# Early loading of the last expert's two down-projection blocks, with their own weight slots, activation buffer and PSUM banks

A Trainium2 kernel in raw Bass, reviewed for correctness before it was run.

## The reference

~~~python
import math
import jax, jax.numpy as jnp
from jax import lax
import numpy as np
D_MODEL = 1024
BATCH = 1
SEQ = 128
DEPTH = 2
DEC_BATCH = 1
DEC_SEQ = 512
PAST_LEN = 128
GRID_W = 64
N_HEADS = 8
HEAD_DIM = 64
W_ATT = N_HEADS * HEAD_DIM
NA_ROWS = 8
NA_COLS = 16
NA_SPAN = 2 * NA_COLS
ROPE_BASE = 10000.0
Q_BLOCK = 128
W_CONV = 512
CONV_K = 31
W_POOL = 512
POOL_WINDOWS = (2, 4, 8, 16)
POOL_GROUP = W_POOL // len(POOL_WINDOWS)
W_SGU = 512
SGU_GROUPS = 4
SGU_GROUP_W = W_SGU // SGU_GROUPS
SGU_CHUNK = 128
N_BRANCH = 4
BRANCH_W = 512
N_EXPERTS = 16
EC_CAPACITY = 2
D_EXPERT = 1024
EPS = 1e-6
NEG_INF = -1e30
IN_SIZES = (W_ATT, W_ATT, W_ATT, 2 * W_CONV, W_POOL, W_SGU, W_SGU, N_BRANCH * D_MODEL)
D_IN = sum(IN_SIZES)
IN_SPLITS = tuple(int(s) for s in np.cumsum(IN_SIZES)[:-1])
kernel_name = "hybrid_diffusion_parallel_mixer_step"
def rmsnorm(x, g):
    xf = x.astype(jnp.float32)
    y = xf * lax.rsqrt(jnp.mean(xf * xf, axis=-1, keepdims=True) + EPS)
    return (y * g.astype(jnp.float32)).astype(x.dtype)
def layernorm(x, g, b):
    xf = x.astype(jnp.float32)
    mu = jnp.mean(xf, axis=-1, keepdims=True)
    var = jnp.mean(jnp.square(xf - mu), axis=-1, keepdims=True)
    y = (xf - mu) * lax.rsqrt(var + EPS)
    return (y * g.astype(jnp.float32) + b.astype(jnp.float32)).astype(x.dtype)
def modulate(h, shift, scale):
    return h * (1 + scale[:, None, :]) + shift[:, None, :]
def adaln(cond, w, b):
    return jax.nn.silu(cond) @ w + b
def axial_rope(x):
    L = x.shape[1]
    t = np.arange(L)
    half = HEAD_DIM // 2
    nf = half // 2
    inv = (1.0 / (ROPE_BASE ** (np.arange(nf) / nf))).astype(np.float32)
    def rot(xa, pos):
        ang = (pos[:, None].astype(np.float32) * inv[None, :]).astype(np.float32)
        cos = jnp.asarray(np.cos(ang))[None, :, None, :]
        sin = jnp.asarray(np.sin(ang))[None, :, None, :]
        x1, x2 = xa[..., :nf], xa[..., nf:]
        return jnp.concatenate([x1 * cos - x2 * sin, x1 * sin + x2 * cos], axis=-1)
    xf = x.astype(jnp.float32)
    out = jnp.concatenate([rot(xf[..., :half], t // GRID_W), rot(xf[..., half:], t % GRID_W)], axis=-1)
    return out.astype(x.dtype)
def dense_context_attention(q, ck, cv):
    B, Lc, H, hd = q.shape
    nb = Lc // Q_BLOCK
    qb = q.reshape(B, nb, Q_BLOCK, H, hd).transpose(1, 0, 2, 3, 4)
    def one(qblk):
        s = jnp.einsum('bqhd,bhkd->bhqk', qblk, ck).astype(jnp.float32)
        p = jax.nn.softmax(s, axis=-1).astype(cv.dtype)
        return jnp.einsum('bhqk,bhkd->bqhd', p, cv)
    o = lax.map(one, qb)
    return o.transpose(1, 0, 2, 3, 4).reshape(B, Lc, H, hd)
def neighbourhood_attention(q_rot, q_plain, k_rot, v, ck, cv, rpb):
    B, L, H, hd = q_rot.shape
    rows = L // GRID_W
    kh = min(NA_ROWS, rows)
    ncb = GRID_W // NA_COLS
    r = np.arange(rows)
    row_idx = np.clip(r - kh // 2, 0, rows - kh)[:, None] + np.arange(kh)[None, :]
    d_row = row_idx - r[:, None] + (NA_ROWS - 1)
    cb = np.arange(ncb)
    span_idx = np.clip(cb * NA_COLS - NA_COLS // 2, 0, GRID_W - NA_SPAN)[:, None] + np.arange(NA_SPAN)[None, :]
    qcol = np.arange(GRID_W).reshape(ncb, NA_COLS)
    col_start = np.clip(qcol - NA_COLS // 2, 0, GRID_W - NA_COLS)
    keycol = span_idx[:, None, :]
    col_valid = (keycol >= col_start[..., None]) & (keycol < col_start[..., None] + NA_COLS)
    d_col = np.clip(keycol - qcol[..., None], -(NA_COLS - 1), NA_COLS - 1) + (NA_COLS - 1)
    bias = rpb.astype(jnp.float32)[:, d_row[:, None, None, :, None], d_col[None, :, :, None, :]]
    bias = jnp.where(jnp.asarray(col_valid)[None, None, :, :, None, :], bias, NEG_INF)
    bias = bias.transpose(1, 2, 0, 3, 4, 5)
    kg = k_rot.reshape(B, rows, GRID_W, H, hd)
    vg = v.reshape(B, rows, GRID_W, H, hd)
    to_rows = lambda a: a.reshape(B, rows, ncb, NA_COLS, H, hd).transpose(1, 0, 2, 3, 4, 5)
    n_loc = kh * NA_SPAN
    def one_row(args):
        qr, qp, ridx, brow = args
        kb = kg[:, ridx][:, :, span_idx]
        vb = vg[:, ridx][:, :, span_idx]
        s_loc = jnp.einsum('bnqhd,bknshd->bnhqks', qr, kb).astype(jnp.float32) + brow[None]
        s_ctx = jnp.einsum('bnqhd,bhcd->bnhqc', qp, ck).astype(jnp.float32)
        s = jnp.concatenate([s_loc.reshape(B, ncb, H, NA_COLS, n_loc), s_ctx], axis=-1)
        p = jax.nn.softmax(s, axis=-1).astype(v.dtype)
        p_loc = p[..., :n_loc].reshape(B, ncb, H, NA_COLS, kh, NA_SPAN)
        p_ctx = p[..., n_loc:]
        return (jnp.einsum('bnhqks,bknshd->bnqhd', p_loc, vb)
                + jnp.einsum('bnhqc,bhcd->bnqhd', p_ctx, cv))
    o = lax.map(one_row, (to_rows(q_rot), to_rows(q_plain), jnp.asarray(row_idx, jnp.int32), bias))
    return o.transpose(1, 0, 2, 3, 4, 5).reshape(B, L, H, hd)
def context_attention_branch(q, k, v):
    B, L = q.shape[:2]
    ck, cv = k.transpose(0, 2, 1, 3), v.transpose(0, 2, 1, 3)
    o = dense_context_attention(q * (HEAD_DIM ** -0.5), ck, cv)
    return o.reshape(B, L, W_ATT), (ck, cv)
def latent_attention_branch(q, k, v, ck, cv, rpb):
    B, L = q.shape[:2]
    scale = HEAD_DIM ** -0.5
    o = neighbourhood_attention(axial_rope(q) * scale, q * scale, axial_rope(k), v, ck, cv, rpb)
    return o.reshape(B, L, W_ATT), None
def conformer_conv(z, conv_w, conv_b, ln_g, ln_b):
    a, g = jnp.split(z, 2, axis=-1)
    y = a * jax.nn.sigmoid(g)
    y = lax.conv_general_dilated(y, conv_w[:, None, :], window_strides=(1,),
                                 padding=[(CONV_K // 2, CONV_K // 2)],
                                 dimension_numbers=('NWC', 'WIO', 'NWC'),
                                 feature_group_count=W_CONV) + conv_b
    return jax.nn.silu(layernorm(y, ln_g, ln_b))
def multiscale_pool(z, pool_w, pool_scale):
    B, L, _ = z.shape
    ng = len(POOL_WINDOWS)
    zg = z.reshape(B, L, ng, POOL_GROUP)
    zf = zg.astype(jnp.float32)
    csum = jnp.concatenate([jnp.zeros((B, 1, ng, POOL_GROUP), jnp.float32), jnp.cumsum(zf, axis=1)], axis=1)
    t = np.arange(L)
    means = []
    for gi, w in enumerate(POOL_WINDOWS):
        lo = np.clip(t - w // 2, 0, L - 1)
        hi = np.clip(t + w - w // 2 - 1, 0, L - 1)
        cnt = jnp.asarray((hi - lo + 1).astype(np.float32))
        means.append((csum[:, hi + 1, gi] - csum[:, lo, gi]) / cnt[None, :, None])
    d = (jnp.stack(means, axis=2) - zf).astype(z.dtype)
    y = jnp.einsum('blgc,gce->blge', d, pool_w).reshape(B, L, W_POOL)
    return y * pool_scale
def spatial_gating(u, v, ln_g, ln_b, sgu_w, sgu_b):
    B, L, _ = u.shape
    nc = L // SGU_CHUNK
    vg = layernorm(v, ln_g, ln_b).reshape(B, nc, SGU_CHUNK, SGU_GROUPS, SGU_GROUP_W)
    mixed = jnp.einsum('gpq,bnqgc->bnpgc', sgu_w, vg) + sgu_b.T[None, None, :, :, None]
    return u * mixed.reshape(B, L, W_SGU)
def expert_choice_ffn(h, w_router, w1, w3, w2):
    B, L, D = h.shape
    cap = EC_CAPACITY * L // N_EXPERTS
    aff = jax.nn.softmax((h @ w_router).astype(jnp.float32), axis=-1)
    gate, idx = lax.top_k(aff.transpose(0, 2, 1), cap)
    xs = jax.vmap(lambda hb, ib: hb[ib])(h, idx)
    a = jnp.einsum('becd,edf->becf', xs, w1)
    b = jnp.einsum('becd,edf->becf', xs, w3)
    y = jnp.einsum('becf,efd->becd', jax.nn.silu(a) * b, w2) * gate[..., None].astype(h.dtype)
    return jax.vmap(lambda yb, ib: jnp.zeros((L, D), yb.dtype).at[ib.reshape(-1)].add(yb.reshape(-1, D)))(y, idx)
def token_mixers(h, attn_fn, lp):
    B, L, _ = h.shape
    proj = h @ lp['w_in']
    q, k, v, z_conv, z_pool, z_u, z_v, z_gate = jnp.split(proj, IN_SPLITS, axis=-1)
    shp = (B, L, N_HEADS, HEAD_DIM)
    o_att, kv = attn_fn(q.reshape(shp), k.reshape(shp), v.reshape(shp))
    o_conv = conformer_conv(z_conv, lp['conv_w'], lp['conv_b'], lp['conv_ln_g'], lp['conv_ln_b'])
    o_pool = multiscale_pool(z_pool, lp['pool_w'], lp['pool_scale'])
    o_sgu = spatial_gating(jax.nn.gelu(z_u), jax.nn.gelu(z_v), lp['sgu_ln_g'], lp['sgu_ln_b'], lp['sgu_w'], lp['sgu_b'])
    branches = jnp.stack([o_att, o_conv, o_pool, o_sgu], axis=2)
    proj_b = jnp.einsum('blnc,ncd->blnd', branches, lp['w_branch'])
    gates = jax.nn.sigmoid(z_gate.reshape(B, L, N_BRANCH, D_MODEL))
    merged = jnp.sum(gates * proj_b, axis=2)
    return merged @ lp['w_out'], kv
def run_layer(x, mod, attn_fn, lp):
    shift1, scale1, gate1, shift2, scale2, gate2 = jnp.split(mod, 6, axis=-1)
    h = modulate(rmsnorm(x, lp['norm1_g']), shift1, scale1)
    mix, kv = token_mixers(h, attn_fn, lp)
    x = x + gate1[:, None, :] * mix
    h2 = modulate(rmsnorm(x, lp['norm2_g']), shift2, scale2)
    x = x + gate2[:, None, :] * expert_choice_ffn(h2, lp['w_router'], lp['w1'], lp['w3'], lp['w2'])
    return x, kv
def setup_inputs(seed: int = 0) -> dict:
    key = jax.random.key(seed)
    ks = iter(jax.random.split(key, 40))
    nrm = lambda shape, s: jax.random.normal(next(ks), shape, jnp.float32) * s
    D = D_MODEL
    return {
        'x_prompt': nrm((BATCH, SEQ, D), 1.0),
        'x_sample': nrm((DEC_BATCH, DEC_SEQ, D), 1.0),
        'cache_k': nrm((DEC_BATCH, DEPTH, N_HEADS, PAST_LEN, HEAD_DIM), 1.0),
        'cache_v': nrm((DEC_BATCH, DEPTH, N_HEADS, PAST_LEN, HEAD_DIM), 1.0),
        'c': nrm((DEC_BATCH, D), 1.0),
        'c_ctx': nrm((D,), 1.0),
        'w_ada': nrm((DEPTH, D, 6 * D), 0.5 * D ** -0.5),
        'b_ada': nrm((DEPTH, 6 * D), 0.02),
        'norm1_g': 1.0 + nrm((DEPTH, D), 0.02),
        'w_in': nrm((DEPTH, D, D_IN), D ** -0.5),
        'rpb': nrm((DEPTH, N_HEADS, 2 * NA_ROWS - 1, 2 * NA_COLS - 1), 0.1),
        'conv_w': nrm((DEPTH, CONV_K, W_CONV), CONV_K ** -0.5),
        'conv_b': nrm((DEPTH, W_CONV), 0.02),
        'conv_ln_g': 1.0 + nrm((DEPTH, W_CONV), 0.02),
        'conv_ln_b': nrm((DEPTH, W_CONV), 0.02),
        'pool_w': nrm((DEPTH, len(POOL_WINDOWS), POOL_GROUP, POOL_GROUP), POOL_GROUP ** -0.5),
        'pool_scale': 1.0 + nrm((DEPTH, W_POOL), 0.02),
        'sgu_ln_g': 1.0 + nrm((DEPTH, W_SGU), 0.02),
        'sgu_ln_b': nrm((DEPTH, W_SGU), 0.02),
        'sgu_w': nrm((DEPTH, SGU_GROUPS, SGU_CHUNK, SGU_CHUNK), SGU_CHUNK ** -0.5),
        'sgu_b': 1.0 + nrm((DEPTH, SGU_GROUPS, SGU_CHUNK), 0.02),
        'w_branch': nrm((DEPTH, N_BRANCH, BRANCH_W, D), BRANCH_W ** -0.5),
        'w_out': nrm((DEPTH, D, D), D ** -0.5),
        'norm2_g': 1.0 + nrm((DEPTH, D), 0.02),
        'w_router': nrm((DEPTH, D, N_EXPERTS), D ** -0.5),
        'w1': nrm((DEPTH, N_EXPERTS, D, D_EXPERT), D ** -0.5),
        'w3': nrm((DEPTH, N_EXPERTS, D, D_EXPERT), D ** -0.5),
        'w2': nrm((DEPTH, N_EXPERTS, D_EXPERT, D), D_EXPERT ** -0.5),
        'final_g': 1.0 + nrm((D,), 0.02),
    }
def reference(x_prompt, x_sample, cache_k, cache_v, c, c_ctx, w_ada, b_ada, norm1_g, w_in, rpb,
              conv_w, conv_b, conv_ln_g, conv_ln_b, pool_w, pool_scale, sgu_ln_g, sgu_ln_b, sgu_w, sgu_b,
              w_branch, w_out, norm2_g, w_router, w1, w3, w2, final_g):
    xp, xs = x_prompt, x_sample
    new_k, new_v = [], []
    for l in range(DEPTH):
        lp = {
            'norm1_g': norm1_g[l], 'w_in': w_in[l],
            'conv_w': conv_w[l], 'conv_b': conv_b[l], 'conv_ln_g': conv_ln_g[l], 'conv_ln_b': conv_ln_b[l],
            'pool_w': pool_w[l], 'pool_scale': pool_scale[l],
            'sgu_ln_g': sgu_ln_g[l], 'sgu_ln_b': sgu_ln_b[l], 'sgu_w': sgu_w[l], 'sgu_b': sgu_b[l],
            'w_branch': w_branch[l], 'w_out': w_out[l], 'norm2_g': norm2_g[l],
            'w_router': w_router[l], 'w1': w1[l], 'w3': w3[l], 'w2': w2[l],
        }
        mod_ctx = adaln(c_ctx[None, :], w_ada[l], b_ada[l])
        xp, (k_l, v_l) = run_layer(xp, mod_ctx, context_attention_branch, lp)
        new_k.append(k_l)
        new_v.append(v_l)
        mod_lat = adaln(c, w_ada[l], b_ada[l])
        ck, cv, rpb_l = cache_k[:, l], cache_v[:, l], rpb[l]
        attn_lat = lambda q, k, v, ck=ck, cv=cv, rpb_l=rpb_l: latent_attention_branch(q, k, v, ck, cv, rpb_l)
        xs, _ = run_layer(xs, mod_lat, attn_lat, lp)
    y_prompt = rmsnorm(xp, final_g)
    y_sample = rmsnorm(xs, final_g)
    new_cache_k = jnp.stack(new_k, axis=1)
    new_cache_v = jnp.stack(new_v, axis=1)
    return (y_prompt, y_sample, new_cache_k, new_cache_v)
_drawn_inputs = setup_inputs
def setup_inputs(seed=0):
    import zlib
    import numpy as np
    out = dict(_drawn_inputs(seed))
    spreads = {}
    factors = {'cache_k': 3.915,
     'cache_v': 3.288,
     'norm1_g': 2.902,
     'rpb': 8.0,
     'conv_b': 7.116,
     'conv_ln_g': 8.0,
     'conv_ln_b': 21.395,
     'pool_scale': 8.0,
     'sgu_ln_g': 8.0,
     'sgu_ln_b': 8.0,
     'sgu_b': 8.0,
     'norm2_g': 6.863,
     'final_g': 7.448}
    for name, (base, spread) in spreads.items():
        noise = np.random.default_rng([zlib.crc32(name.encode()), seed]).standard_normal(out[name].shape)
        drawn = base * np.exp(spread * noise) if base else spread * noise
        out[name] = __import__('jax').numpy.asarray(drawn.astype(out[name].dtype))
    for name, factor in factors.items():
        out[name] = (out[name] * factor).astype(out[name].dtype)
    return out
~~~

## The kernel before

This version passed the check below.

Parts that the change does not touch are left out, as marked.

~~~python
from contextlib import ExitStack
import numpy as np
import concourse.bass as bass
from concourse import mybir
F32 = mybir.dt.float32
U32 = mybir.dt.uint32
I32 = mybir.dt.int32
ALU = mybir.AluOpType
ACT = mybir.ActivationFunctionType
AX = mybir.AxisListType.X
P = 128
LAYERS = 2
D = 1024
KC = D // P
LAT, CTX = 512, 128
TOK = LAT + CTX
HALF = TOK // 2
TT = TOK // P
HEADS, HD = 8, 64
PAIRS = HEADS // 2
GRID_W, ROWS, COLS = 64, LAT // 64, 16
BW = 512
BC = BW // P
TAPS = 31
CPAD = TAPS // 2
CLEN = LAT + CPAD + CTX
CCTX = LAT + CPAD
PPAD = 8
PLEN = PPAD + LAT + PPAD + CTX + PPAD
PCTX = PPAD + LAT + PPAD
NE = 16
CAPL, CAPC = 2 * LAT // NE, 2 * CTX // NE
CAP = CAPL + CAPC
HELPED = 48
HALVES = 2 * NE
EPS = 1e-6
NEG = -1e30
SLOTS = 3
CONV_TURNS = [((11, 1, 0), (26, 2, 0), (43, 3, 0), (47, 0, 3), (52, 0, 6), (54, 0, 7), (59, 1, 3), (64, 1, 6), (66, 1, 7),
# ... lines 40 to 42 left out
ACT_CHUNKS = 2
WIDE = 48
WCOLS = 64
PIECE = 16384
ADA_BLOCKS = 12
ADA_EARLY = (4, 4)
PHASES = ("conv0", "conv1", "pool", "u", "v", "q", "k", "val")
GATE_ORDER = (2, 3, 1, 0)
# ... lines 51 to 53 left out
TILES = [("conv0", 0), ("conv0", 1), ("conv0", 2), ("ada", 4), ("conv0", 3), ("conv1", 0), ("conv1", 1), ("ada", 5),
         ("conv1", 2), ("conv1", 3)]
PAIRED = ("pool", "u", "q", "k", "val")
PROJ = 2 * len(PAIRED)
MIX_ORDER = []
GATE_PAIRS = KC // 2 * 4
HK = KC // 2
for _l in range(LAYERS):
    _order = [("ada", _n) for _n in range(ADA_EARLY[0])] if _l == 0 else []
    for _name in PHASES:
        _n = ada_phase(_l, _name)
        _order += [(_name, 0)] if (_l, _name) != (0, "conv0") else []
        _order += [("ada", _n)] if _n is not None else []
    _order.insert(ADA_EARLY[0] if _l == 0 else 0, ("sums", 0))
    _order += [("pair", _p) for _p in range(GATE_PAIRS)]
    MIX_ORDER.append(_order + [("out", 0), ("out", 1)])
NEXT_ADA = [("ada", _n) for _n in range(ADA_EARLY[1])]
EXP_BLOCKS = 6
FIRST_BLOCKS, LOOP_BLOCKS, LAST_BLOCKS = 4, 3 * (HALVES - 2), 2
SLOT_OF, FILL_OF, USED_OF, TENANT_OF, MIX_AT, EXP_AT, BLOCK_AT = [], [], [], [], [], [], [{}, {}]
PAIR_SLOTS = [(2, 0), (2, 0)]
SUM_SLOT = 1
ADA_SLOTS = (0, 1, 2, 0)
FIRST_SLOTS = (7, 3, 6, 0)
LOOP_SLOTS = (4, 1, 5, 2, 7, 3)
AHEAD = 8
PHASE_SLOT = dict(conv0=2, conv1=0, pool=2, u=0, v=2, q=0, k=2, val=0)
def ada_slot(l, n):
    if n < ADA_EARLY[0]:
        return n % SLOTS
    return 2 if (l, n) == (0, 4) else {5: 2, 6: 0, 7: 2, 8: 0, 9: 2, 10: 0, 11: 2}.get(n, 0)
def take(slot, l=None, block=None, expert=None):
    if block:
        BLOCK_AT[l][block] = len(SLOT_OF)
    before = [i for i, s in enumerate(SLOT_OF) if s == slot]
    FILL_OF.append(len(before))
    USED_OF.append(sum(TENANT_OF[i][1] is None for i in before))
    SLOT_OF.append(slot)
    TENANT_OF.append((before[-1] if before else None, expert))
def expert_done(n):
    if n < FIRST_BLOCKS:
        return ("a_done", "b_done")[n % 2], n // 2 + 1
    if n >= FIRST_BLOCKS + LOOP_BLOCKS:
        return "y_done", HALVES - LAST_BLOCKS + 1 + n - FIRST_BLOCKS - LOOP_BLOCKS
    i, kind = divmod(n - FIRST_BLOCKS, 3)
    return (("a_done", i + 3), ("b_done", i + 3), ("y_done", i + 1))[kind]
for _l in range(LAYERS):
    MIX_AT.append(len(SLOT_OF))
    for _n, _b in enumerate(MIX_ORDER[_l]):
        if _b[0] in PHASE_SLOT:
            _slot = PHASE_SLOT[_b[0]]
        elif _b[0] == "ada":
            _slot = ada_slot(_l, _b[1])
        else:
            _slot = SUM_SLOT if _b[0] == "sums" or _b == ("out", 0) else PAIR_SLOTS[_l][0 if _b[0] == "out" else _b[1] % 2]
        take(_slot, _l, _b)
    for _n, _b in enumerate(NEXT_ADA if _l == 0 else []):
        take(ADA_SLOTS[_n], 1, _b)
    EXP_AT.append(len(SLOT_OF))
    for _n in range(EXP_BLOCKS * NE):
        take(FIRST_SLOTS[_n] if _n < FIRST_BLOCKS else LOOP_SLOTS[(_n - FIRST_BLOCKS) % EXP_BLOCKS], expert=(_l, _n))
def tile_count(phase, m):
    return m + 1 + {"conv0": 0, "conv1": 4, "v": 8}[phase]
def mods(l, norm, k):
    return k // 2 + 1 if (l, norm) == (0, 0) else 4 + 2 * l + norm
SQUARES = [("in", 0), ("conv", 0), ("mix", 0), ("in", 1), ("conv", 1), ("mix", 1), ("in", 2)]
SQ_AT, ADD_AT, NORM_AT = {}, {}, {}
_sq = _add = _norm = 0
for _key in SQUARES:
    SQ_AT[_key], ADD_AT[_key] = _sq, _add
    _later = _key[0] == "in" and _key[1]
    _sq += 0 if _later else BC if _key[0] == "conv" else KC
    _add += 0 if _later else 3 if _key[0] == "conv" else KC - 1
    if _key[0] != "conv":
        NORM_AT[_key] = _norm
        _norm += 1
PER_LAYER = dict(
    x_stored=16, x_back=16, params_in=16, cache_in=32, pads_zero=1,
    tile_done=13, conv_sig=8, conv_in=8, pool_in=8, u_ready=4, zv_ready=5, q_in=8, k_in=8, v_in=8,
    conv_summed=1, conv_mean=1, conv_centred=8, conv_var=1, conv_norm=6, conv_ready=4,
    pool_d=4, poolw_done=4, pool_ready=8, sgu_norm=5, sgu_mixed=4, sgu_ready=4, turned=8, roped=8,
    v_turned=5, v_tok=5, prob_pad=1, bias_built=24,
# ... lines 136 to 138 left out
    gates_laid=1,
    xs_first=3, xs_parked=15, xs_ready=15, a_done=32, b_done=32, b_used=32, sil_ready=32, act_ready=32,
    gates_wide=1, index_ready=9, y_done=32, y_copied=33, y_scaled=32, y_added=15, y_helped=1, x_ready=2, sq_act=5, sq_dve=3, sq_pool=1, sq_sum=1)
def _layout(parts):
    at, out = 0, {}
# ... lines 144 to 147 left out
PAR, NPAR = _layout([("b_ada", 48), ("g1", KC), ("g2", KC), ("conv_b", BC), ("conv_g", BC),
                     ("conv_beta", BC), ("pool_scale", BC), ("conv_w", BC * TAPS), ("router", KC * NE),
                     ("pool_w", BW), ("sgu_w", BW), ("sgu_g", BW), ("sgu_beta", BW), ("sgu_b", BW)])
CON, NCON = _layout([("ident", P), ("ones", P), ("cos", LAT), ("sin", LAT), ("perm", P),
                     ("mask", 3 * 32), ("edge", 4 * 2 * 8), ("final_g", KC)])
PAR_FIRST, CON_FIRST = PAR["g2"], CON["cos"]
# ... lines 154 to 157 left out
def step_kernel(nc, a):
    with ExitStack() as ctx:
        def sb(name, n):
            return ctx.enter_context(nc.sbuf_tensor(name, [P, n], F32))
        def sem(name):
            return ctx.enter_context(nc.semaphore(name))
# ... lines 164 to 166 left out
        region_m = sb("region_m", KC * TOK)
        region_b = sb("region_b", 3 * BC * TOK + BC * 656)
        region_r = sb("region_r", 7168)
        params = sb("params", NPAR)
# ... lines 171 to 179 left out
        PS = [ctx.enter_context(nc.psum_tensor(f"ps{i}", [P, 2, 512], F32)) for i in range(4)]
# ... lines 181 to 191 left out
        sig2 = sig[:, :].rearrange("p (b t) -> p b t", b=2)
        br_att = region_b[:, 0:2560].rearrange("p (c t) -> p c t", c=BC)
        br_pool = region_b[:, 2560:5120].rearrange("p (c t) -> p c t", c=BC)
        br_sgu = region_b[:, 5120:7680].rearrange("p (c t) -> p c t", c=BC)
        br_conv = region_b[:, 7680:7680 + BC * 656].rearrange("p (c t) -> p c t", c=BC)
        YP = CPAD + LAT + CPAD + CTX + CPAD
        ypad = region_b[:, 0:BC * YP].rearrange("p (b t) -> p b t", b=BC)
        vT = br_att
        first_block = region_x[:, 1024:5120]
# ... lines 201 to 223 left out
        BK = BC // 2
        BANKS = [PS[1 - b // 2][:, b % 2, :] for b in range(4)]
        br_sums = ring[:, PAIR_SLOTS[0][0] * 4096 + 3072:PAIR_SLOTS[0][0] * 4096 + 3840].rearrange(
            "p (s k n) -> p s k n", s=3, k=BK)
        br_terms = region_b[:, 2560:4480].rearrange("p (s k t) -> p s k t", s=3, k=BK)
        branch = [region_b[:, 4480:5120], params[:, PAR["sgu_g"] + TOK:PAR["sgu_g"] + 2 * TOK]]
        branch_in = {0: br_att, 1: br_conv[:, :, 0:TOK], 2: br_pool, 3: br_sgu}
        OUT_BANKS = [PS[2 + m][:, 0, :] if m < 2 else PS[m % 2][:, 0, :] for m in range(KC)]
# ... lines 232 to 247 left out
            at = SLOT_OF[proj_block(l, q)] * 4096
            return ring[:, at:at + 4096].rearrange("p (k n) -> p k n", k=KC)[:, :, q % 2 * 2 * P:(q % 2 + 1) * 2 * P]
        def pair_weights(l, p):
            at = PAIR_SLOTS[l][p % 2] * 4096
            return ring[:, at:at + 2048].rearrange("p (k n) -> p k n", k=KC), \
                ring[:, at + 2048:at + 3072].rearrange("p (k n) -> p k n", k=BC)
        gv = region_x[:, 2560:5120].rearrange("p (t c) -> p t c", t=TT)
        mixed = region_x[:, 1920:2560]
        ctx_sq = sig[:, 128:128 + KC * CTX].rearrange("p (k t) -> p k t", k=KC)
        nmax, rsum, rinv = small[:, 0:2], small[:, 2:4], small[:, 4:6]
        stats6 = small[:, 8:38].rearrange("p (t s) -> p t s", t=TT)
        stats2 = small[:, 38:48].rearrange("p (t s) -> p t s", t=TT)
        vroot = small[:, 48:53]
        merged = region_x[:, :].rearrange("p (k t) -> p k t", k=KC)
        slots = [ring[:, b * 4096:(b + 1) * 4096] for b in range(SLOTS)] + \
            [region_b[:, 6144:10240], region_b[:, 2048:6144], region_x[:, 0:4096], region_r[:, 3072:7168], spare[:, :]]
        xs = region_r[:, 0:KC * CAP].rearrange("p (k c) -> p k c", k=KC)
        HC = 4 * CAP
        sil = [region_x[:, 4096 + b * HC:4096 + (b + 1) * HC] for b in range(2)]
        xs_next = region_b[:, 0:KC * CAP].rearrange("p (k c) -> p k c", k=KC)
        act = region_b[:, 640:640 + KC * CAP].rearrange("p (f c) -> p f c", f=KC)
        y_gated = [region_r[:, 1664:2304].rearrange("p (k c) -> p k c", k=KC),
                   region_r[:, 2560:3200].rearrange("p (k c) -> p k c", k=KC)]
        token_gates = region_b[:, 1280:1920].rearrange("p (k c) -> p k c", k=KC)
        GATE_BANKS = [(PS[1][:, 1, 0:6 * CAP], 0, 6), (PS[3][:, 0, 0:6 * CAP], 6, 6), (PS[3][:, 1, 0:4 * CAP], 12, 4)]
        gates_laid = sq[0:NE, 0:NE * CAP].rearrange("p (e c) -> p e c", e=NE)
        x_sq = region_x[:, :].rearrange("p (k t) -> p k t", k=KC)
        logit_flat = region_r[:, 1664:2304]
        affW = region_r[0:NE, 640:1280]
        best = region_r[0:NE, 1280:1280 + CAP]
        aff = rstd[:, 0:80].rearrange("p (t e) -> p t e", t=TT)
        best_raw = region_r[0:NE, 1536:1536 + CAP].bitcast(U32)
        index = region_r[0:NE, 1536:1536 + CAP].bitcast(I32)
        rt_max, rt_sum = small[:, 56:61], small[:, 61:66]
        slot_loaded = [sem(f"slot_loaded{i}") for i in range(len(slots))]
        slot_used = [sem(f"slot_used{i}") for i in range(len(slots))]
        x_in = [sem("x_in0"), sem("x_in1")]
        start_in, mod_in, consts_in, first_in = sem("start_in"), sem("mod_in"), sem("consts_in"), sem("first_in")
        cond_in, cond_ready = sem("cond_in"), sem("cond_ready")
        stored, kv_stored, bias_in = sem("stored"), sem("kv_stored"), sem("bias_in")
        out_ready = sem("out_ready")
        names = """x_stored x_back params_in cache_in dve_step pool_step
            squared square_used norm_sum var_ready root_ready xr_ready h_ready hc_ready ada_rows ada_row_in ada_turned ada_part_in ada_half mod_sum mod_ready
# ... lines 291 to 297 left out
            gates_laid
            xs_first xs_parked xs_ready a_done b_done b_used sil_ready act_ready
            gates_wide index_ready y_done y_copied y_scaled y_added y_helped x_ready sq_act sq_dve sq_pool sq_sum""".split()
        S = {n: sem(n) for n in names}
        block = ctx.enter_context(nc.Block())
        def linker(eng, own):
            n = {}
            def inc(ins, name=own, by=1):
                n[name] = n.get(name, 0) + by
                ins.then_inc(S[name], by)
                return n[name]
            def link(ins, name=own):
                eng.wait_ge(S[name], inc(ins, name))
            return link, inc
        def needs(eng, l):
            def need(name, n):
# ... lines 314 to 316 left out
        def _(sp):
            def load(n, src):
                s, last = SLOT_OF[n], TENANT_OF[n][0]
                if last is not None and TENANT_OF[last][1]:
                    l, block = TENANT_OF[last][1]
                    needs(sp, l)(*expert_done(block))
                else:
                    sp.wait_ge(slot_used[s], USED_OF[n] + 1)
                sp.dma_start(slots[s][:, 0:src.shape[1]], src).then_inc(slot_loaded[s], 16)
            for half in range(2):
                at = slice(half * KC * TOK // 2, (half + 1) * KC * TOK // 2)
                sp.dma_start(region_m[:, at], a["x0"][:, at]).then_inc(x_in[half], 16)
            for slot in range(len(slots)):
                sp.sem_inc(slot_used[slot], 1)
            for l in range(LAYERS):
                need = needs(sp, l)
                def expert_block(n):
                    if n < FIRST_BLOCKS:
                        return a["w_first"][l, n]
                    n -= FIRST_BLOCKS
                    return a["w_exp"][l, n // 3, n % 3] if n < LOOP_BLOCKS else a["w_last"][l, n - LOOP_BLOCKS]
                def load_expert(n):
                    load(EXP_AT[l] + n, expert_block(n))
                def load_bias(head):
                    if head:
# ... lines 342 to 346 left out
                for n, (name, p) in enumerate(MIX_ORDER[l]):
                    if name == "sums":
                        continue
                    if name == "pair" and p in (4, 7, 9):
                        load_bias({4: 3, 7: 5, 9: 7}[p])
                    load(MIX_AT[l] + n, a["w_pair"][l, p] if name == "pair" else a[f"w_mix{l}"][whole])
                    whole += name != "pair"
                    if name == "pair" and p in (0, 1, 3, 6, 8):
                        load_bias({0: 0, 1: 1, 3: 2, 6: 4, 8: 6}[p])
                    if (name, p) == ("pair", 11):
                        load_expert(0)
                    if (name, p) == ("pair", 12):
                        need("o_ready", 2 * PAIRS)
                        sp.wait_ge(kv_stored, 2 * 16 * (l + 1))
                        load_expert(2)
                    if (name, p) == ("pair", 13):
                        need("br_step", 56)
                        load_expert(1)
                    if (l, n) == (0, 0):
                        sp.dma_start(first_block, a["w_conv0"]).then_inc(first_in, 16)
                need("br_read", 32)
                load_expert(4)
                if l == 0:
                    for n, b in enumerate(NEXT_ADA[:SLOTS]):
                        load(BLOCK_AT[1][b], a["w_ada"][n])
                else:
                    load_expert(3)
                    load_expert(5)
                need("ctx_out_done", 2)
                load_expert(6)
                if l == 0:
                    for at, b in enumerate(NEXT_ADA[SLOTS:], SLOTS):
                        load(BLOCK_AT[1][b], a["w_ada"][at])
                    load_expert(5)
                load_expert(7)
                if l == 0:
                    load_expert(3)
                for n in range(AHEAD, EXP_BLOCKS * NE):
                    load_expert(n)
            for k in range(KC):
                sp.wait_ge(out_ready, k + 1)
                sp.dma_start(a["y"][:, k, :], h[:, k, :]).then_inc(stored, 16)
            sp.wait_ge(stored, 16 * KC)
            sp.wait_ge(kv_stored, 2 * 16 * LAYERS)
        @block.tensor
        def _(pe):
            pending = []
            def mm(*args, **kw):
                ins = pe.matmul(*args, **kw)
                if pending:
                    ins.then_inc(slot_used[pending.pop(0)], 1)
                return ins
            def weights(n, turns=0):
                s = SLOT_OF[n]
                pe.wait_ge(slot_loaded[s], 16 * (FILL_OF[n] + 1 + turns))
                return slots[s].rearrange("p (k n) -> p k n", k=KC)
            def read(n):
                pending.append(SLOT_OF[n])
            def columns(split):
                return ((0, 0, HALF), (1, HALF, TOK)) if split == "half" else ((0, 0, LAT), (1, LAT, TOK))
            def over_partitions(ps, total, ranges, done):
                for b, t0, t1 in ranges:
                    last = (pe.matmul if b else mm)(ps[:, b, 0:t1 - t0], ones, total[:, t0:t1], start=True, stop=True)
                last.then_inc(done, 1)
            def norm_sum(key):
# ... lines 412 to 415 left out
                if key[1] == 0:
                    pe.wait_ge(S["square_used"], ADD_AT[key] + KC - 1)
                    over_partitions(PS[2], rstd, columns("half"), S["norm_sum"])
                    return
                need = needs(pe, key[1] - 1)
                for step, (name, n, k) in enumerate((("sq_dve", 1, 5), ("sq_act", 3, 2), ("sq_pool", 1, 1), ("sq_sum", 1, 7))):
                    need(name, n)
                    for b, t0, t1 in columns("half"):
                        last = (pe.matmul if step else mm)(PS[1][:, b, 0:t1 - t0], ones, x_sq[:, k, t0:t1], start=step == 0, stop=step == 3)
                last.then_inc(S["norm_sum"], 1)
            def h_chunk(where, l, k):
                pe.wait_ge(S["h_ready"], KC * NORM_AT[where, l] + k + 1)
                if k >= ACT_CHUNKS and where == "in":
                    pe.wait_ge(S["hc_ready"], (KC - ACT_CHUNKS) * l + k - ACT_CHUNKS + 1)
            def layer(l):
# ... lines 431 to 877 left out
                def next_ada(*steps):
                    for step, n in steps:
                        if l + 1 == LAYERS:
                            return
                        if step == "rows":
                            ada_rows(l + 1, n, PS[1])
                        else:
# ... lines 885 to 900 left out
                def context_sum():
# ... lines 902 to 905 left out
                    last.then_inc(S["ctx_norm_sum"], 1)
                def turn_tokens(first, rows, n, done):
                    for t in (range(LAT // P) if first else (LAT // P,)):
                        last = pe.transpose(PS[2][0:n, t // 4, (t % 4) * P:(t % 4 + 1) * P], rows(t), ident)
                    last.then_inc(S[done], 1)
                def turn_logits(part):
# ... lines 912 to 921 left out
                need("xc_mixed", 2)
                next_ada(("rows", 0))
                logits("ctx", range(KC))
                next_ada(("turn", 0), ("rows", 1))
                turn_logits(2)
                next_ada(("turn", 1), ("rows", 2))
                turn_affinities(2)
                next_ada(("turn", 2), ("rows", 3), ("turn", 3))
                a_ps, b_ps = PS[0][:, 0, 0:HC], PS[0][:, 1, 0:HC]
                y_ps = PS[1][:, 0, 0:HC]
                def spread_gates():
                    need("gates_laid", 1)
                    if l + 1 < LAYERS:
                        pe.wait_ge(S["ada_part_in"], ADA_BLOCKS * (l + 1) + ADA_EARLY[l + 1])
                    for ps, e, n in GATE_BANKS:
                        last = pe.matmul(ps, ones[0:NE, :], sq[0:NE, e * CAP:(e + n) * CAP], start=True, stop=True)
                    last.then_inc(S["gates_wide"], 1)
                def expert_block(n, turns, ps, moving, done):
                    w = weights(EXP_AT[l] + n, turns)
                    for m in range(4):
                        for k in range(KC):
                            for at in range(0, P, WCOLS):
                                z = (m, k, at) == (3, KC - 1, P - WCOLS)
                                ins = (pe.matmul if z else mm)(
                                    ps[at:at + WCOLS, m * CAP:(m + 1) * CAP],
                                    w[:, k, m * P + at:m * P + at + WCOLS], moving[:, k, :],
                                    start=k == 0, stop=k == KC - 1, tile_position=(0, at))
                    ins.then_inc(S[done], 1)
                def up_blocks(i, n, turns, first):
                    if not first:
                        need("sil_ready", i)
                    expert_block(n, turns, a_ps, xs, "a_done")
                    if not first:
                        need("b_used", i)
                    expert_block(n + 1, turns, b_ps, xs, "b_done")
                def down_block(i, n, turns):
                    need("y_copied", i - 1)
                    need("act_ready", i - 1)
                    expert_block(n, turns, y_ps, act, "y_done")
                need("xs_first", 3)
                up_blocks(0, 0, 0, True)
                spread_gates()
                up_blocks(1, 2, 0, False)
                with pe.Fori(1, NE) as e:
                    need("xs_ready", e)
                    up_blocks(2 * e, FIRST_BLOCKS, e - 1, False)
                    down_block(2 * e, FIRST_BLOCKS + 2, e - 1)
                    up_blocks(2 * e + 1, FIRST_BLOCKS + 3, e - 1, False)
                    down_block(2 * e + 1, FIRST_BLOCKS + 5, e - 1)
                for b in range(LAST_BLOCKS):
                    need("y_copied", HALVES - 1 + b)
                    need("act_ready", HALVES)
                    expert_block(FIRST_BLOCKS + LOOP_BLOCKS + b, 0, y_ps, act, "y_done")
                norm_sum(("in", l + 1))
                assert not pending
            pe.wait_ge(cond_ready, 1)
            for l in range(LAYERS):
                layer(l)
        @block.scalar
        def _(sc):
            sc.dma_start(cond[:, :], a["cond"]).then_inc(cond_in, 16)
            sc.dma_start(consts[:, 0:CON_FIRST], a["consts"][:, 0:CON_FIRST]).then_inc(start_in, 16)
            sc.dma_start(params[:, 0:PAR_FIRST], a["params"][0][:, 0:PAR_FIRST]).then_inc(mod_in, 16)
            sc.wait_ge(cond_in, 16)
            sc.activation(cond[:, :], cond[:, :], ACT.Silu).then_inc(cond_ready, 1)
            def square(key, k, src, n):
                if k >= 3:
                    sc.wait_ge(S["square_used"], ADD_AT[key] + k - 2)
                dst = sq2[:, k % 2, 0:n] if k else rstd[:, 0:n]
                sc.activation(dst, src, ACT.Square).then_inc(S["squared"], 1)
            def root(var, ap):
                sc.wait_ge(S["var_ready"], var)
                sc.activation(ap, ap, ACT.Sqrt).then_inc(S["root_ready"], 1)
            def modulate(l, norm, chunks=range(KC)):
# ... lines 996 to 1013 left out
            def layer(l):
# ... lines 1015 to 1020 left out
                def ada_parts_beside(phase, ps):
                    ada_parts_in(l, ada_phase(l, phase), ps)
                def proj_copy(q, step, bank, m, half):
                    need("gate_step", 7 * q + step)
                    sc.activation(tile_out[m][:, half * HALF:(half + 1) * HALF], bank[:, 0:HALF], ACT.Copy)\
                        .then_inc(S["gate_copy"], 1)
                def tile_free(q, m):
# ... lines 1028 to 1178 left out
                def copy_turned(u, hb):
# ... lines 1180 to 1189 left out
                    sc.activation(sq[:, 896:896 + n * P], PS[2][:, 1, 0:n * P], ACT.Copy).then_inc(S["pt_ready"], 1)
                def copy_product(p, step, bank, m, half):
                    need("gate_step", 7 * (p + PROJ) + step)
                    sc.activation(gate[m][:, half * HALF:(half + 1) * HALF], bank[:, 0:HALF], ACT.Copy)\
                        .then_inc(S["gate_copy"], 1)
                def branch_copy(p, step, bank, m, half):
                    j = p - 4
                    need("br_step", 7 * j + step)
# ... lines 1198 to 1302 left out
                def silu(i):
                    need("a_done", i + 1)
                    if i >= 2:
                        need("act_ready", i // 2 * 2)
                    sc.activation(sil[i % 2], PS[0][:, 0, 0:HC], ACT.Silu).then_inc(S["sil_ready"], 1)
                def next_slots(e, c0, c1):
                    if e < NE:
                        return take_slots(nc, sc, mybir.EngineType.Activation, index, e, h, xs_next, c0, c1)
                next_slots(1, 0, CAP // 2)
                silu(0)
                next_slots(1, CAP // 2, CAP).then_inc(S["xs_parked"], 1)
                silu(1)
                for e in range(1, NE):
# ... lines 1316 to 1319 left out
                    if e < NE - 1:
                        next_slots(e + 1, CAP // 2, CAP).then_inc(S["xs_parked"], 1)
                    silu(2 * e + 1)
                need("x_ready", 2)
# ... lines 1324 to 1329 left out
        def _(v):
# ... lines 1331 to 1363 left out
            def layer(l):
# ... lines 1365 to 1535 left out
                def softmax_out(i):
                    if 0 <= i - 2 < len(units):
                        for hb in range(2):
                            normed(i - 2, hb)
                def sum_products(p, step, copy, bank, m, half, op):
                    need("gate_step", 7 * (p + PROJ) + step)
                    need("gate_copy", 4 * (p + PROJ) + copy)
                    dst = gate[m][:, half * HALF:(half + 1) * HALF]
                    link(v.tensor_tensor(dst, bank[:, 0:HALF], dst, op), "gate_sum")
                def sum_branches(p, step, copy, bank, m, half, op):
                    j = p - 4
                    need("br_step", 7 * j + step)
                    need("br_copy", 4 * j + copy)
                    dst = branch[m][:, half * HALF:(half + 1) * HALF]
                    link(v.tensor_tensor(dst, bank[:, 0:HALF], dst, op), "br_sum")
                def branch_sums(p):
# ... lines 1552 to 1626 left out
                v.wait_ge(S["norm_sum"], NORM_AT["mix", l] + 1)
                inc(v.tensor_scalar(rstd[:, 0:LAT], PS[2][:, 0, :], 1.0 / D, EPS, ALU.mult, ALU.add), "var_ready")
                v.wait_ge(S["root_ready"], 4 * l + 4)
                link(v.reciprocal(rstd[:, 0:LAT], rstd[:, 0:LAT]))
# ... lines 1631 to 1673 left out
                    top(c, 0, 0, LAT, CAPL)
                need("aff_turned", 2)
                link(v.tensor_copy(affW[:, LAT:TOK], PS[2][0:NE, 1, 0:CTX]), "aff_copied")
                for c in range(CAPL, CAP, 8):
                    top(c, CAPL, LAT, TOK, CAPC)
                link(v.tensor_scalar(best_raw[:, CAPL:CAP], best_raw[:, CAPL:CAP], float(LAT), None, ALU.add), "index_ready")
                take_slots(nc, v, mybir.EngineType.DVE, index, 0, h, xs, CAPL + 5, CAPL + 11).then_inc(S["xs_first"], 1)
                v.tensor_tensor(gates_laid, best.unsqueeze(1).broadcast_to([NE, NE, CAP]),
                                ident[0:NE, 0:NE].unsqueeze(2).broadcast_to([NE, NE, CAP]), ALU.mult).then_inc(S["gates_laid"], 1)
                for g, (c0, c1) in enumerate(((0, CAPL), (CAPL, CAP))):
                    link(v.tensor_copy(token_gates[:, :, c0:c1],
                                       mod3[:, 40:48, g:g + 1].broadcast_to([P, KC, c1 - c0])))
                flat = lambda t: t.rearrange("p k c -> p (k c)")
                def copy_y(j):
                    e, half = divmod(j, 2)
                    rows = slice(4 * half, 4 * half + 4)
                    need("y_done", j + 1)
                    if e >= 2:
                        need("y_added", e - 1)
                    bank, first, _ = GATE_BANKS[e // 6]
                    gates = bank[:, (e - first) * CAP:(e - first + 1) * CAP]
                    v.tensor_tensor(y_gated[e % 2][:, rows, :], PS[1][:, 0, 0:HC].rearrange("p (k c) -> p k c", k=4),
                                    token_gates[:, rows, :], ALU.mult).then_inc(S["y_copied"], 1)
                    need("y_copied", j + 2)
                    if j == 0:
                        need("gates_wide", 1)
                    v.tensor_tensor(y_gated[e % 2][:, rows, :], y_gated[e % 2][:, rows, :], gates.unsqueeze(1).broadcast_to([P, 4, CAP]),
                                    ALU.mult).then_inc(S["y_scaled"], 1)
                v.sem_inc(S["y_copied"], 1)
                for i in range(HALVES):
                    e, half = divmod(i, 2)
                    need("b_done", i + 1)
                    need("sil_ready", i + 1)
                    if half == 0:
                        inc(v.tensor_tensor(sil[0], PS[0][:, 1, 0:HC], sil[0], ALU.mult), "b_used")
                    elif e < NE - 1:
                        need("xs_parked", e + 1)
                        v.tensor_copy(flat(xs), flat(xs_next)).then_inc(S["xs_ready"], 1)
                    if e:
                        copy_y(i - 2)
                    if half:
                        link(v.tensor_tensor(flat(act)[:, HC:2 * HC], PS[0][:, 1, 0:HC], sil[1], ALU.mult), "b_used")
                        v.tensor_copy(flat(act)[:, 0:HC], sil[0]).then_inc(S["act_ready"], 2)
                    if i == HALVES - 2 and l + 1 < LAYERS:
                        v.wait_ge(S["params_in"], 16 * (l + 2))
                        modulation(l + 1, 0, "g1", mod_next)
                need("y_scaled", HALVES - 2)
                need("y_added", NE - 2)
                add_slots(nc, v, mybir.EngineType.DVE, index, NE - 2, x, y_gated, HELPED, CAP).then_inc(S["y_helped"], 1)
                copy_y(HALVES - 2)
                copy_y(HALVES - 1)
                need("y_scaled", HALVES)
                need("y_added", NE - 1)
                need("y_helped", 1)
                add_slots(nc, v, mybir.EngineType.DVE, index, NE - 1, x, y_gated, CAP // 2, CAP).then_inc(S["x_ready"], 1)
                need("x_ready", 2)
                for k in (5, 6, 7):
                    v.tensor_tensor(x_sq[:, k, :], x[:, k, :], x[:, k, :], ALU.mult).then_inc(S["sq_dve"], 1)
                need("sq_dve", 3)
                link(v.tensor_tensor(x_sq[:, 7, :], x_sq[:, 7, :], x_sq[:, 6, :], ALU.add))
                need("sq_act", 4)
                link(v.tensor_tensor(x_sq[:, 7, :], x_sq[:, 7, :], x_sq[:, 3, :], ALU.add))
# ... lines 1736 to 1746 left out
        def _(g):
            link, inc = linker(g, "pool_step")
            def ada_sum(l, n, raw):
                g.wait_ge(S["ada_part_in"], ADA_BLOCKS * l + n + 1)
# ... lines 1751 to 1768 left out
            def layer(l):
# ... lines 1770 to 1781 left out
                last = TENANT_OF[at_sums][0]
                if last is not None and TENANT_OF[last][1]:
                    needs(g, l - 1)(*expert_done(TENANT_OF[last][1][1]))
                else:
# ... lines 1786 to 1792 left out
                link(g.tensor_tensor(early_third, h_high[:, :, right], h_low[:, :, right], ALU.subtract), "h_sum")
                g.sem_inc(slot_loaded[SUM_SLOT], 16)
                def weight_sums(q):
                    if q < PROJ:
# ... lines 1797 to 1802 left out
                    def free(step):
                        if q == 0:
                            need("tile_done", 4)
                        elif q == PROJ and step == 2:
                            need("poolw_done", BC)
                        elif q == PROJ:
# ... lines 1809 to 1917 left out
                need("index_ready", 9)
                take_slots(nc, g, mybir.EngineType.Pool, index, 0, h, xs, CAPL + 11, CAP).then_inc(S["xs_first"], 1)
                def add_rows(e):
                    need("y_scaled", 2 * e + 2)
# ... lines 1922 to 1936 left out
def slot_columns(nc, which, index, e, c0, c1):
    for c in range(c0, c1, 8):
# ... lines 1939 to 1942 left out
        for i in range(n):
            yield c + i, bass.ds(at[i], 1)
def add_slots(nc, eng, which, index, e, x, y_gated, c0, c1):
    for c, token in slot_columns(nc, which, index, e, c0, c1):
        last = eng.tensor_tensor(x[:, :, token], x[:, :, token], y_gated[e % 2][:, :, c:c + 1], ALU.add)
    return last
def take_slots(nc, eng, which, index, e, h, into, c0, c1):
    for c, token in slot_columns(nc, which, index, e, c0, c1):
        if which == mybir.EngineType.Activation:
# ... lines 1952 to 1967 left out
def _constants():
# ... lines 1969 to 1997 left out
    for name, value in (("cos", np.tile(cos, (2, 1))), ("sin", np.tile(sin, (2, 1))), ("ident", np.eye(P)),
# ... lines 1999 to 2010 left out
def kernel(**inputs):
# ... lines 2012 to 2014 left out
    L = LAYERS
# ... lines 2016 to 2072 left out
    a = {k: nc.dram_tensor(f"in_{k}", v.shape, F32, kind="ExternalInput").ap() for k, v in arrays.items()}
    a["x_store"] = nc.dram_tensor("x_store", (P, KC * TOK), F32, kind="Internal").ap()
    for name, shape in (("y", (P, KC, TOK)), ("new_k", (L, P, PAIRS, CTX)), ("new_v", (L, CTX, BW))):
        a[name] = nc.dram_tensor(f"out_{name}", shape, F32, kind="ExternalOutput").ap()
# ... lines 2077 to 2084 left out
~~~

## The change

The last expert's two down blocks leave the rotating weight slots and take slots 6 and 0, which fall idle after expert 0. Their weights are therefore loaded near the start of the expert loop instead of at its tail. The last expert's activations go straight into `act_last`, in the space that `xs_next` no longer needs, and the two outputs land in separate banks of `PS[2]`. The tensor engine can then run both blocks back to back, with no wait on `y_copied` and no copy of `sil[0]`.

~~~diff
--- before.py
+++ after.py
@@ -75,8 +75,9 @@
 SUM_SLOT = 1
 ADA_SLOTS = (0, 1, 2, 0)
 FIRST_SLOTS = (7, 3, 6, 0)
 LOOP_SLOTS = (4, 1, 5, 2, 7, 3)
+LAST_SLOTS = (6, 0)
 AHEAD = 8
 PHASE_SLOT = dict(conv0=2, conv1=0, pool=2, u=0, v=2, q=0, k=2, val=0)
 def ada_slot(l, n):
     if n < ADA_EARLY[0]:
@@ -110,9 +111,11 @@
     for _n, _b in enumerate(NEXT_ADA if _l == 0 else []):
         take(ADA_SLOTS[_n], 1, _b)
     EXP_AT.append(len(SLOT_OF))
     for _n in range(EXP_BLOCKS * NE):
-        take(FIRST_SLOTS[_n] if _n < FIRST_BLOCKS else LOOP_SLOTS[(_n - FIRST_BLOCKS) % EXP_BLOCKS], expert=(_l, _n))
+        _at = _n - FIRST_BLOCKS
+        take(FIRST_SLOTS[_n] if _at < 0 else LOOP_SLOTS[_at % EXP_BLOCKS] if _at < LOOP_BLOCKS else LAST_SLOTS[_at - LOOP_BLOCKS],
+             expert=(_l, _n))
 def tile_count(phase, m):
     return m + 1 + {"conv0": 0, "conv1": 4, "v": 8}[phase]
 def mods(l, norm, k):
     return k // 2 + 1 if (l, norm) == (0, 0) else 4 + 2 * l + norm
@@ -265,8 +268,10 @@
         HC = 4 * CAP
         sil = [region_x[:, 4096 + b * HC:4096 + (b + 1) * HC] for b in range(2)]
         xs_next = region_b[:, 0:KC * CAP].rearrange("p (k c) -> p k c", k=KC)
         act = region_b[:, 640:640 + KC * CAP].rearrange("p (f c) -> p f c", f=KC)
+        act_last = region_b[:, 0:KC * CAP].rearrange("p (f c) -> p f c", f=KC)
+        last_banks = [PS[2][:, b, 0:HC] for b in range(2)]
         y_gated = [region_r[:, 1664:2304].rearrange("p (k c) -> p k c", k=KC),
                    region_r[:, 2560:3200].rearrange("p (k c) -> p k c", k=KC)]
         token_gates = region_b[:, 1280:1920].rearrange("p (k c) -> p k c", k=KC)
         GATE_BANKS = [(PS[1][:, 1, 0:6 * CAP], 0, 6), (PS[3][:, 0, 0:6 * CAP], 6, 6), (PS[3][:, 1, 0:4 * CAP], 12, 4)]
@@ -380,9 +385,12 @@
                     load_expert(5)
                 load_expert(7)
                 if l == 0:
                     load_expert(3)
-                for n in range(AHEAD, EXP_BLOCKS * NE):
+                for n in range(AHEAD, FIRST_BLOCKS + LOOP_BLOCKS):
+                    if n == FIRST_BLOCKS + EXP_BLOCKS:
+                        for b in range(LAST_BLOCKS):
+                            load_expert(FIRST_BLOCKS + LOOP_BLOCKS + b)
                     load_expert(n)
             for k in range(KC):
                 sp.wait_ge(out_ready, k + 1)
                 sp.dma_start(a["y"][:, k, :], h[:, k, :]).then_inc(stored, 16)
@@ -968,11 +976,10 @@
                     down_block(2 * e, FIRST_BLOCKS + 2, e - 1)
                     up_blocks(2 * e + 1, FIRST_BLOCKS + 3, e - 1, False)
                     down_block(2 * e + 1, FIRST_BLOCKS + 5, e - 1)
                 for b in range(LAST_BLOCKS):
-                    need("y_copied", HALVES - 1 + b)
                     need("act_ready", HALVES)
-                    expert_block(FIRST_BLOCKS + LOOP_BLOCKS + b, 0, y_ps, act, "y_done")
+                    expert_block(FIRST_BLOCKS + LOOP_BLOCKS + b, 0, last_banks[b], act_last, "y_done")
                 norm_sum(("in", l + 1))
                 assert not pending
             pe.wait_ge(cond_ready, 1)
             for l in range(LAYERS):
@@ -1691,9 +1698,10 @@
                     if e >= 2:
                         need("y_added", e - 1)
                     bank, first, _ = GATE_BANKS[e // 6]
                     gates = bank[:, (e - first) * CAP:(e - first + 1) * CAP]
-                    v.tensor_tensor(y_gated[e % 2][:, rows, :], PS[1][:, 0, 0:HC].rearrange("p (k c) -> p k c", k=4),
+                    y = PS[1][:, 0, 0:HC] if e < NE - 1 else last_banks[half]
+                    v.tensor_tensor(y_gated[e % 2][:, rows, :], y.rearrange("p (k c) -> p k c", k=4),
                                     token_gates[:, rows, :], ALU.mult).then_inc(S["y_copied"], 1)
                     need("y_copied", j + 2)
                     if j == 0:
                         need("gates_wide", 1)
@@ -1704,15 +1712,19 @@
                     e, half = divmod(i, 2)
                     need("b_done", i + 1)
                     need("sil_ready", i + 1)
                     if half == 0:
-                        inc(v.tensor_tensor(sil[0], PS[0][:, 1, 0:HC], sil[0], ALU.mult), "b_used")
+                        into = sil[0] if e < NE - 1 else flat(act_last)[:, 0:HC]
+                        inc(v.tensor_tensor(into, PS[0][:, 1, 0:HC], sil[0], ALU.mult), "b_used")
                     elif e < NE - 1:
                         need("xs_parked", e + 1)
                         v.tensor_copy(flat(xs), flat(xs_next)).then_inc(S["xs_ready"], 1)
+                    if i == HALVES - 1:
+                        link(v.tensor_tensor(flat(act_last)[:, HC:2 * HC], PS[0][:, 1, 0:HC], sil[1], ALU.mult), "b_used")
+                        v.sem_inc(S["act_ready"], 2)
                     if e:
                         copy_y(i - 2)
-                    if half:
+                    if half and e < NE - 1:
                         link(v.tensor_tensor(flat(act)[:, HC:2 * HC], PS[0][:, 1, 0:HC], sil[1], ALU.mult), "b_used")
                         v.tensor_copy(flat(act)[:, 0:HC], sil[0]).then_inc(S["act_ready"], 2)
                     if i == HALVES - 2 and l + 1 < LAYERS:
                         v.wait_ge(S["params_in"], 16 * (l + 2))
~~~

## The check

The check is the build for the chip, then a run in the instruction-level simulator with its race detector on. The run must end, and the outputs must be finite and agree with the reference within bounds. The ways it can end:

A. it passes
B. a data race: two accesses to the same memory (SBUF, PSUM or DRAM) that nothing orders, a PSUM bank conflict among them
C. a semaphore race: a wait that different increments can meet, or an increment or clear that is not ordered with a wait and can change what the wait sees
D. deadlock or hang: instructions wait on each other for ever, whether the build finds the cycle, the simulator stops, or the run times out
E. NaN or inf turns up in an output or on the way
F. wrong values: finite, but they differ from the reference by more than the check allows
G. a read of memory that was never written or still holds another tile's data, or an access out of bounds
H. the build refuses the kernel: no space, an operand or instruction that the hardware rules do not allow, or a check of the builder such as low-precision accumulation
I. the chip stops the program with an error

## The review, before the run

**Slot bookkeeping.** There are 4 + 90 + 2 = 96 blocks, so blocks 94 and 95 get slots 6 and 0. Their earlier tenants are blocks 2 and 3, so SP waits for `a_done` 2 and `b_done` 2. Both come before the `a_done` 3 that load 10 needs, so SP's order makes no cycle. The next tenants wait for `y_done` 31 and 32, which are the right readers. `FILL_OF` and `USED_OF` are recomputed generically.

**Memory behind slot 6.** This place deserves the least trust.
- Slot 6 is `region_r[:, 3072:7168]`. `y_gated[1]` is `region_r[:, 2560:3200]`. They share columns 3072 to 3199.
- Before the change this was safe. Slot 6 held only block 2 in this phase, and block 2 is finished at `a_done` 2. The first odd expert's output is written much later.
- Now block 94 is loaded at `n == FIRST_BLOCKS + EXP_BLOCKS`, right after load 9, and must survive until the end of the loop.
- During that time `copy_y(j)` for e = 1, 3, …, 13 writes `y_gated[e % 2][:, rows, :]`. With half = 1 it covers columns 2880 to 3199, which includes the shared 128.

Ordering of those two writers:
- SP issues the DMA after `a_done` 2. Its completion is signalled only on `slot_loaded[6]`.
- The only later wait on that fill is in PE's `weights(EXP_AT[l] + 94)`, after the loop.
- VectorE's first conflicting write is `copy_y(3)`, gated by `y_done` 4 and earlier counts. None of these carries the DMA's completion.
- PE does wait for block 10, issued later on the same queue. The Trainium skill's page on DMA says completion is not FIFO per issuing engine, so that wait does not stand in for this one.
- GpSimd's adds from `y_gated[1]` are equally unordered with the DMA.

Even if the DMA always lands first, the data is lost. Columns 3072 to 3199 are `w[:, 0, 0:128]` of block 94, the k = 0 weights for output chunk m = 0. They would hold expert 13's scaled output when PE reads them, so expert 15's first 128 output features would be wrong.

**`act_last`, columns 0 to 639 of `region_b`.** It aliases `xs_next`. ScalarE's last gather is for expert 15, and VectorE copies it out at i = 29. The write at i = 30 is later on VectorE and also waits for `b_done` 31, which depends on that copy through `xs_ready` 15. Slots 3 and 4 start at 6144 and 2048, `act` covers 640 to 1279 and `token_gates` 1280 to 1919. Safe.

**`act_ready`.** Fifteen increments of 2 plus `v.sem_inc(S["act_ready"], 2)` give 32. The last follows a `link` on `b_used`, so both halves of `act_last` are complete. Safe.

**`b_used`.** There is still one per i, 32 in all. PE's `need("b_used", 31)` is met at i = 30. Safe.

**Progress at the tail.** VectorE at i = 31 needs `b_done` 32 and `sil_ready` 32. PE reaches these before `down_block(31)`, which needs `y_copied` 30 from `copy_y(28)` at i = 30. `copy_y(29)` then gets `y_done` 30. No cycle.

**PSUM.** `last_banks` are the two banks of `PS[2]`, whose earlier readers precede `act_ready` 32. `copy_y(30)` reads bank 0 while PE fills bank 1. Block 94 no longer touches `PS[1]`, so dropping the `y_copied` wait is sound. `norm_sum` rewrites `PS[1]` only after `sq_dve`. Safe.

**Shapes and initialisation.** Each half is 4 × 80 = 320 columns, within one bank. Both halves of `act_last` are written before PE reads them.

The `region_r` overlap is a real fault. A detector that orders DMAs only through their semaphores reports it at `copy_y(3)`, long before outputs are compared. One that treats the SP queue as FIFO would leave it to the value check.

A 3%, B 70%, C 2%, D 2%, E 1%, F 19%, G 2%, H 1%, I 0%

Forecast: B

## The result

The version gave wrong values.

~~~text
output 0 (1, 128, 1024): relative error 6.069e-01 (under 2e-2 is asked for); farthest at (0, 45, 52): -150.9041748046875 for 7.9999284744262695
output 1 (1, 512, 1024): relative error 5.531e-01 (under 2e-2 is asked for); farthest at (0, 248, 67): 187.92713928222656 for 9.516557693481445
output 2 (1, 2, 8, 128, 64): relative error 2.683e-01 (under 2e-2 is asked for); farthest at (0, 1, 5, 85, 56): -7.69362211227417 for 10.648720741271973
output 3 (1, 2, 8, 128, 64): relative error 2.742e-01 (under 2e-2 is asked for); farthest at (0, 1, 6, 57, 7): 10.771431922912598 for -5.613957405090332
~~~

## The repair

A later version passed the same check. Against the failing version:

~~~diff
--- before.py
+++ after.py
@@ -70,19 +70,18 @@
 NEXT_ADA = [("ada", _n) for _n in range(ADA_EARLY[1])]
 EXP_BLOCKS = 6
 FIRST_BLOCKS, LOOP_BLOCKS, LAST_BLOCKS = 4, 3 * (HALVES - 2), 2
 SLOT_OF, FILL_OF, USED_OF, TENANT_OF, MIX_AT, EXP_AT, BLOCK_AT = [], [], [], [], [], [], [{}, {}]
 PAIR_SLOTS = [(2, 0), (2, 0)]
 SUM_SLOT = 1
 ADA_SLOTS = (0, 1, 2, 0)
 FIRST_SLOTS = (7, 3, 6, 0)
 LOOP_SLOTS = (4, 1, 5, 2, 7, 3)
-LAST_SLOTS = (6, 0)
 AHEAD = 8
 PHASE_SLOT = dict(conv0=2, conv1=0, pool=2, u=0, v=2, q=0, k=2, val=0)
 def ada_slot(l, n):
     if n < ADA_EARLY[0]:
         return n % SLOTS
     return 2 if (l, n) == (0, 4) else {5: 2, 6: 0, 7: 2, 8: 0, 9: 2, 10: 0, 11: 2}.get(n, 0)
 def take(slot, l=None, block=None, expert=None):
     if block:
         BLOCK_AT[l][block] = len(SLOT_OF)
@@ -106,21 +105,19 @@
         elif _b[0] == "ada":
             _slot = ada_slot(_l, _b[1])
         else:
             _slot = SUM_SLOT if _b[0] == "sums" or _b == ("out", 0) else PAIR_SLOTS[_l][0 if _b[0] == "out" else _b[1] % 2]
         take(_slot, _l, _b)
     for _n, _b in enumerate(NEXT_ADA if _l == 0 else []):
         take(ADA_SLOTS[_n], 1, _b)
     EXP_AT.append(len(SLOT_OF))
     for _n in range(EXP_BLOCKS * NE):
-        _at = _n - FIRST_BLOCKS
-        take(FIRST_SLOTS[_n] if _at < 0 else LOOP_SLOTS[_at % EXP_BLOCKS] if _at < LOOP_BLOCKS else LAST_SLOTS[_at - LOOP_BLOCKS],
-             expert=(_l, _n))
+        take(FIRST_SLOTS[_n] if _n < FIRST_BLOCKS else LOOP_SLOTS[(_n - FIRST_BLOCKS) % EXP_BLOCKS], expert=(_l, _n))
 def tile_count(phase, m):
     return m + 1 + {"conv0": 0, "conv1": 4, "v": 8}[phase]
 def mods(l, norm, k):
     return k // 2 + 1 if (l, norm) == (0, 0) else 4 + 2 * l + norm
 SQUARES = [("in", 0), ("conv", 0), ("mix", 0), ("in", 1), ("conv", 1), ("mix", 1), ("in", 2)]
 SQ_AT, ADD_AT, NORM_AT = {}, {}, {}
 _sq = _add = _norm = 0
 for _key in SQUARES:
     SQ_AT[_key], ADD_AT[_key] = _sq, _add
@@ -380,22 +377,19 @@
                 need("ctx_out_done", 2)
                 load_expert(6)
                 if l == 0:
                     for at, b in enumerate(NEXT_ADA[SLOTS:], SLOTS):
                         load(BLOCK_AT[1][b], a["w_ada"][at])
                     load_expert(5)
                 load_expert(7)
                 if l == 0:
                     load_expert(3)
-                for n in range(AHEAD, FIRST_BLOCKS + LOOP_BLOCKS):
-                    if n == FIRST_BLOCKS + EXP_BLOCKS:
-                        for b in range(LAST_BLOCKS):
-                            load_expert(FIRST_BLOCKS + LOOP_BLOCKS + b)
+                for n in range(AHEAD, EXP_BLOCKS * NE):
                     load_expert(n)
             for k in range(KC):
                 sp.wait_ge(out_ready, k + 1)
                 sp.dma_start(a["y"][:, k, :], h[:, k, :]).then_inc(stored, 16)
             sp.wait_ge(stored, 16 * KC)
             sp.wait_ge(kv_stored, 2 * 16 * LAYERS)
         @block.tensor
         def _(pe):
             pending = []
~~~

## Which parts matter

Each of these was run through the same check:

- only the part of the repair at lines 115 to 117 (from `_at = _n - FIRST_BLOCKS`) of the failing version: deadlocked ("DeadlockException: Deadlock detected! / simulate(): machine quiescent with 40 timeline(s) still parked — deadlock: /   core 0 I-187: parked on SemWait { wait: SyncWait { sync_type: semaphore, id: 223, ant_name: Some("a_done"), wait_mode: sem_ge_imm, wait_value: Some(31), wait_reg: None }, receive_overhead_ns: 0 }")
- only the part of the repair at lines 389 to 392 (from `for n in range(AHEAD, FIRST_BLOCKS + LOOP_BLOCKS):`) of the failing version: failed with a data race ("RaceCondition: Single-core race (core 0) / WRITE(region_r) without proper synchronization with prior op WRITE(region_r) which is DVE instruction #910, but this WRITE is only synchronized with DVE instructions through #907. The current op is SDMA packets on HWDGE queue of SP (qSPDynamicHW) engines 0,1,2,3,4,5,6,7,8,9,10,11,12,13,14,15 (#146 on engine 0). / Prior Instruction I-29223 : DVE TensorTensor wait:S[y_added]>=12 out=[dt.float32@region_r_set+2880:[[7168, 128], [1, 320]]] in=[dt.float32@ps1_set:[[1024, 128], [1, 320]], dt.float32@region_b_set+1600:[")
- the repair without its part at lines 79 to 79 (from `LAST_SLOTS = (6, 0)`) of the failing version: passed the check
- the repair without its part at lines 389 to 392 (from `for n in range(AHEAD, FIRST_BLOCKS + LOOP_BLOCKS):`) of the failing version: deadlocked ("DeadlockException: Deadlock detected! / simulate(): machine quiescent with 40 timeline(s) still parked — deadlock: /   core 0 I-187: parked on SemWait { wait: SyncWait { sync_type: semaphore, id: 223, ant_name: Some("a_done"), wait_mode: sem_ge_imm, wait_value: Some(31), wait_reg: None }, receive_overhead_ns: 0 }")

## Why

**The shared bytes.** The change gives block 94, the first down block of expert 15, slot 6 through `LAST_SLOTS = (6, 0)`. Slot 6 is `region_r[:, 3072:7168]`. The odd experts' output buffer is `region_r[:, 2560:3200]`, so columns 3072 to 3199 belong to both. Before the change, slot 6 held only block 2 in this phase. That block is finished at `a_done` 2, long before an odd expert's output is written.

**The order of events.** SP loads block 94 at `n == FIRST_BLOCKS + EXP_BLOCKS`, just before block 10. PE reads it only after the loop, behind `need("act_ready", HALVES)`. In between, `copy_y(j)` for odd e and half = 1 writes region_r columns 2880 to 3199, for e = 1, 3, …, 13. The last of these is `copy_y(27)`, at i = 29. The `v.sem_inc(S["act_ready"], 2)` that releases PE comes at i = 31. PE therefore reads expert 13's scaled output where weights should be.

**Which weights.** The overwritten columns are the first 128 of the slot: `w[:, 0, 0:128]`, the k = 0 chunk for m = 0. With the usual chunk order, expert 15's output features 0 to 127 go wrong for its 64 latent and 16 context tokens. The farthest elements of outputs 0 and 1 are at features 52 and 67, inside that range. The farthest elements of the two caches are both at layer index 1, as expected if layer 0's expert output carries the damage into layer 1.

**Why no race came first.** Every access was evidently ordered for the detector.
- PE's read follows VectorE's write through `act_ready`.
- For the DMA against VectorE, a path exists. PE waits for block 10 in trip e = 2, and block 10 was queued after block 94. VectorE reaches `copy_y(3)` at i = 5, after `need("b_done", i + 1)`, which needs that trip.
- The Trainium skill's DMA page says each engine's semaphore write lands after every earlier write from that engine. The tool's text shows the region_r load on engines 0 to 15.
- No run prints which path the detector followed.

**The repair.** It returns blocks 94 and 95 to `LOOP_SLOTS`, where (94 − 4) % 6 = 0 gives slot 4 and block 95 gets slot 1. It also loads them in plain order at the end. Slot 4 is `region_b[:, 2048:6144]`, clear of `y_gated`. This cures the overlap by giving up the early load.

The two parts must go together:
- **Slot choice reverted, early load kept.** In SP's code the load of block 94 stands before that of block 10. Slot 4's previous tenant is block 88, and `expert_done(88)` is `a_done` 31. SP is parked on that, while PE needs block 10 to leave trip 2. This matches the printed `wait_value: Some(31)`. The repair without lines 389 to 392 stops the same way.
- **Load order reverted, slot 6 kept.** Block 94's own wait is for `a_done` 2, met long before, and SP's waits for the loads just before it, up to `b_done` 30 and `y_done` 28, do not cover `copy_y(27)`, so the two race. The prior instruction has `out` at region_r + 2880 and `S[y_added]>=12`. From `need("y_added", e - 1)`, e = 13 with half = 1, which is `copy_y(27)` in layer 0. The message confirms the overlap.

The constant on line 79 is irrelevant once unused; that run passed. `act_last`, `last_banks`, the dropped `y_copied` wait in PE and the new `act_ready` increment all remain in the passing version, so they are not at fault.

**Not settled.** No run shows whether slot 0 alone would have been safe for block 95, nor how much of the error comes directly from layer 0 or through layer 1.

## On a chip

It would give wrong numbers on a chip too. By the code's own ordering, VectorE overwrites 128 columns of loaded weights before TensorE reads them, and nothing reloads them. This rests on the code and the simulator's wrong values; no chip run is shown.

## The review in hindsight

The review named the cause, down to columns 3072 to 3199 and expert 13's values under `w[:, 0, 0:128]`, but chose B at 70% and left F at 19%.

The step that went wrong was its reading of the DMA page: "completion is not FIFO per issuing engine, so that wait does not stand in for this one." It took that sentence as general. The same page says that an engine's semaphore write lands only after every earlier write from that engine. Its counterexample is a later DMA that uses fewer engines than the earlier one. `sp.dma_start(slots[s][:, 0:src.shape[1]], src)` always writes 128 partitions, and the page gives 16 engines for a 128-partition tile. Block 10's full count therefore covers block 94.

The statement "None of these carries the DMA's completion" does not hold for `y_done` 4, which it names, and the list of gates also leaves out `b_done` 6. VectorE waits for that count too before `copy_y(3)`, and both counts lie behind PE's wait for block 10, two loads later on the same queue. Tracing these gates back to that wait and counting engines for the two DMAs would have argued against a race report and left the lost weights to the value check. The review's last sentence on the fault did name this outcome.

## What to carry to other kernels

When a load is moved earlier into an idle buffer, list every write to those bytes from the load to the read, including tensors that alias only part of the buffer. Ordered accesses do not protect data: a write that is properly ordered between a load and its reader passes a race detector and still destroys the contents. Before forecasting a race with a DMA when the full count of a later DMA on the same queue is waited for, count the engines each one uses; in a kernel, still wait on the semaphore of the DMA whose data is needed. Slot choice and load order belong together: restoring only one of them here gave a deadlock or a race.
